# Split-weight ring of the expert-pair phase taken from five slots to four, with the pool engine's partial sums given their own SBUF allocation

A Trainium2 kernel in raw Bass, reviewed for correctness before it was run.

## The reference

~~~python
import jax, jax.numpy as jnp
from jax import lax
import numpy as np
D_MODEL = 1024
BATCH = 1
SEQ = 256
DEPTH = 2
CHUNK = 64
Q_BLOCK = 128
EPS = 1e-6
N_MOD = 6
MLA_HEADS = 8
MLA_NOPE = 64
MLA_ROPE = 32
MLA_V = 64
Q_LORA = 256
KV_LORA = 128
ROPE_BASE = 10000.0
SB_HEADS = 8
SB_HEAD_DIM = 64
MLA_WIDTH = MLA_HEADS * MLA_V
SB_WIDTH = SB_HEADS * SB_HEAD_DIM
MIX_WIDTH = MLA_WIDTH + SB_WIDTH
IN_COLS = Q_LORA + KV_LORA + MLA_ROPE + 3 * SB_WIDTH
SPLIT_POINTS = (Q_LORA, Q_LORA + KV_LORA, Q_LORA + KV_LORA + MLA_ROPE,
                Q_LORA + KV_LORA + MLA_ROPE + SB_WIDTH,
                Q_LORA + KV_LORA + MLA_ROPE + 2 * SB_WIDTH)
D_FF = 2560
N_EXPERTS = 8
TOP_K = 2
D_FF_EXPERT = 3584
N_DENSE = (DEPTH + 1) // 2
N_MOE = DEPTH // 2
kernel_name = 'hymba_mla_stickbreaking_moe_adaln_chunk_causal'
def rms_norm(x, g):
    xf = x.astype(jnp.float32)
    y = xf * lax.rsqrt(jnp.mean(xf * xf, axis=-1, keepdims=True) + EPS)
    return (y * g.astype(jnp.float32)).astype(x.dtype)
def apply_rotary(x, cos, sin):
    half = x.shape[-1] // 2
    x1, x2 = x[..., :half], x[..., half:]
    cos = cos.astype(x.dtype)
    sin = sin.astype(x.dtype)
    return jnp.concatenate([x1 * cos - x2 * sin, x2 * cos + x1 * sin], axis=-1)
def swiglu(x, w_gate, w_up, w_down):
    return (jax.nn.silu(x @ w_gate) * (x @ w_up)) @ w_down
def sweep_query_blocks(q, block_fn):
    b, h, s, dq = q.shape
    nb = s // Q_BLOCK
    qb = jnp.moveaxis(q.reshape(b, h, nb, Q_BLOCK, dq), 2, 0)
    out = lax.map(lambda args: block_fn(args[0], args[1]), (qb, jnp.arange(nb)))
    return jnp.moveaxis(out, 0, 2).reshape(b, h, s, out.shape[-1])
def mla_attention(q, k, v):
    scale = (MLA_NOPE + MLA_ROPE) ** -0.5
    key_chunk = jnp.arange(k.shape[2]) // CHUNK
    def block(qblk, i):
        q_chunk = (i * Q_BLOCK + jnp.arange(Q_BLOCK)) // CHUNK
        allowed = key_chunk[None, :] <= q_chunk[:, None]
        logits = jnp.einsum('bhqd,bhkd->bhqk', qblk, k,
                            preferred_element_type=jnp.float32) * scale
        logits = jnp.where(allowed, logits, -jnp.inf)
        p = jax.nn.softmax(logits, axis=-1)
        return jnp.einsum('bhqk,bhkd->bhqd', p.astype(v.dtype), v)
    return sweep_query_blocks(q, block)
def stick_breaking_attention(q, k, v):
    scale = SB_HEAD_DIM ** -0.5
    key_idx = jnp.arange(k.shape[2])
    def block(qblk, i):
        q_idx = i * Q_BLOCK + jnp.arange(Q_BLOCK)
        strict = key_idx[None, :] < q_idx[:, None]
        z = jnp.einsum('bhqd,bhkd->bhqk', qblk, k,
                       preferred_element_type=jnp.float32) * scale
        log_keep = jnp.where(strict, jax.nn.log_sigmoid(-z), 0.0)
        key_axis = log_keep.ndim - 1
        log_stick = lax.cumsum(log_keep, axis=key_axis, reverse=True) - log_keep
        a = jnp.where(strict, jnp.exp(jax.nn.log_sigmoid(z) + log_stick), 0.0)
        return jnp.einsum('bhqk,bhkd->bhqd', a.astype(v.dtype), v)
    return sweep_query_blocks(q, block)
def token_mixer(h, cos, sin, w_in, g_q_lat, w_uq, g_kv_lat, w_ukv, g_grp_mla, g_grp_sb, w_out):
    b, s, _ = h.shape
    proj = h @ w_in
    c_q, c_kv, k_rope, q_sb, k_sb, v_sb = jnp.split(proj, SPLIT_POINTS, axis=-1)
    q = (rms_norm(c_q, g_q_lat) @ w_uq).reshape(b, s, MLA_HEADS, MLA_NOPE + MLA_ROPE)
    q_nope = q[..., :MLA_NOPE]
    q_rope = apply_rotary(q[..., MLA_NOPE:], cos[:, :, None, :], sin[:, :, None, :])
    kv = (rms_norm(c_kv, g_kv_lat) @ w_ukv).reshape(b, s, MLA_HEADS, MLA_NOPE + MLA_V)
    k_nope, v_mla = kv[..., :MLA_NOPE], kv[..., MLA_NOPE:]
    k_rope = apply_rotary(k_rope, cos, sin)
    q_mla = jnp.concatenate([q_nope, q_rope], axis=-1)
    k_mla = jnp.concatenate(
        [k_nope, jnp.broadcast_to(k_rope[:, :, None, :], (b, s, MLA_HEADS, MLA_ROPE))], axis=-1)
    o_mla = mla_attention(q_mla.transpose(0, 2, 1, 3), k_mla.transpose(0, 2, 1, 3),
                          v_mla.transpose(0, 2, 1, 3))
    o_mla = o_mla.transpose(0, 2, 1, 3).reshape(b, s, MLA_WIDTH)
    def heads(t):
        return t.reshape(b, s, SB_HEADS, SB_HEAD_DIM).transpose(0, 2, 1, 3)
    o_sb = stick_breaking_attention(heads(q_sb), heads(k_sb), heads(v_sb))
    o_sb = o_sb.transpose(0, 2, 1, 3).reshape(b, s, SB_WIDTH)
    merged = jnp.concatenate([rms_norm(o_mla, g_grp_mla), rms_norm(o_sb, g_grp_sb)], axis=-1)
    return merged @ w_out
def moe_swiglu(h, w_router, b_router, w_gate, w_up, w_down):
    b, s, d = h.shape
    t = h.reshape(b * s, d)
    logits = (t @ w_router + b_router).astype(jnp.float32)
    top_vals, top_idx = lax.top_k(logits, TOP_K)
    top_w = jax.nn.softmax(top_vals, axis=-1)
    combine = jnp.sum(jax.nn.one_hot(top_idx, N_EXPERTS, dtype=jnp.float32) * top_w[..., None],
                      axis=1).astype(t.dtype)
    out = jnp.zeros_like(t)
    for e in range(N_EXPERTS):
        out = out + combine[:, e:e + 1] * swiglu(t, w_gate[e], w_up[e], w_down[e])
    return out.reshape(b, s, d)
def setup_inputs(seed: int = 0) -> dict:
    key = jax.random.key(seed)
    ks = jax.random.split(key, 24)
    f32 = jnp.float32
    def nrm(k, shape, scale):
        return jax.random.normal(k, shape, f32) * scale
    def gain(k, shape):
        return 1.0 + 0.1 * jax.random.normal(k, shape, f32)
    offset = jax.random.randint(ks[2], (BATCH, 1), 0, 64) * CHUNK
    positions = (offset + jnp.arange(SEQ, dtype=jnp.int32)[None, :]).astype(jnp.int32)
    return {
        'x': nrm(ks[0], (BATCH, SEQ, D_MODEL), 1.0),
        'c': nrm(ks[1], (BATCH, D_MODEL), 1.0),
        'positions': positions,
        'w_ada': nrm(ks[3], (DEPTH, D_MODEL, N_MOD * D_MODEL), 0.5 * D_MODEL ** -0.5),
        'b_ada': nrm(ks[4], (DEPTH, N_MOD * D_MODEL), 0.02),
        'g_mix': gain(ks[5], (DEPTH, D_MODEL)),
        'g_ffn': gain(ks[6], (DEPTH, D_MODEL)),
        'w_in': nrm(ks[7], (DEPTH, D_MODEL, IN_COLS), D_MODEL ** -0.5),
        'g_q_lat': gain(ks[8], (DEPTH, Q_LORA)),
        'w_uq': nrm(ks[9], (DEPTH, Q_LORA, MLA_HEADS * (MLA_NOPE + MLA_ROPE)), Q_LORA ** -0.5),
        'g_kv_lat': gain(ks[10], (DEPTH, KV_LORA)),
        'w_ukv': nrm(ks[11], (DEPTH, KV_LORA, MLA_HEADS * (MLA_NOPE + MLA_V)), KV_LORA ** -0.5),
        'g_grp_mla': gain(ks[12], (DEPTH, MLA_WIDTH)),
        'g_grp_sb': gain(ks[13], (DEPTH, SB_WIDTH)),
        'w_out': nrm(ks[14], (DEPTH, MIX_WIDTH, D_MODEL), MIX_WIDTH ** -0.5),
        'w_ff_gate': nrm(ks[15], (N_DENSE, D_MODEL, D_FF), D_MODEL ** -0.5),
        'w_ff_up': nrm(ks[16], (N_DENSE, D_MODEL, D_FF), D_MODEL ** -0.5),
        'w_ff_down': nrm(ks[17], (N_DENSE, D_FF, D_MODEL), D_FF ** -0.5),
        'w_router': nrm(ks[18], (N_MOE, D_MODEL, N_EXPERTS), D_MODEL ** -0.5),
        'b_router': nrm(ks[19], (N_MOE, N_EXPERTS), 0.01),
        'w_ex_gate': nrm(ks[20], (N_MOE, N_EXPERTS, D_MODEL, D_FF_EXPERT), D_MODEL ** -0.5),
        'w_ex_up': nrm(ks[21], (N_MOE, N_EXPERTS, D_MODEL, D_FF_EXPERT), D_MODEL ** -0.5),
        'w_ex_down': nrm(ks[22], (N_MOE, N_EXPERTS, D_FF_EXPERT, D_MODEL), D_FF_EXPERT ** -0.5),
        'g_final': gain(ks[23], (D_MODEL,)),
    }
def reference(x, c, positions, w_ada, b_ada, g_mix, g_ffn, w_in, g_q_lat, w_uq, g_kv_lat,
              w_ukv, g_grp_mla, g_grp_sb, w_out, w_ff_gate, w_ff_up, w_ff_down, w_router,
              b_router, w_ex_gate, w_ex_up, w_ex_down, g_final):
    half = MLA_ROPE // 2
    inv_freq = ROPE_BASE ** (-jnp.arange(half, dtype=jnp.float32) / half)
    ang = positions.astype(jnp.float32)[..., None] * inv_freq
    cos, sin = jnp.cos(ang), jnp.sin(ang)
    c_act = jax.nn.silu(c)
    for layer in range(DEPTH):
        mod = c_act @ w_ada[layer] + b_ada[layer]
        shift_m, scale_m, gate_m, shift_f, scale_f, gate_f = [
            m[:, None, :] for m in jnp.split(mod, N_MOD, axis=-1)]
        h = rms_norm(x, g_mix[layer]) * (1.0 + scale_m) + shift_m
        mixed = token_mixer(h, cos, sin, w_in[layer], g_q_lat[layer], w_uq[layer],
                            g_kv_lat[layer], w_ukv[layer], g_grp_mla[layer], g_grp_sb[layer],
                            w_out[layer])
        x = x + gate_m * mixed
        h = rms_norm(x, g_ffn[layer]) * (1.0 + scale_f) + shift_f
        if layer % 2 == 0:
            i = layer // 2
            y = swiglu(h, w_ff_gate[i], w_ff_up[i], w_ff_down[i])
        else:
            i = layer // 2
            y = moe_swiglu(h, w_router[i], b_router[i], w_ex_gate[i], w_ex_up[i], w_ex_down[i])
        x = x + gate_f * y
    return rms_norm(x, g_final)
_drawn_inputs = setup_inputs
def setup_inputs(seed=0):
    import zlib
    import numpy as np
    out = dict(_drawn_inputs(seed))
    spreads = {}
    factors = {'g_q_lat': 3.918, 'b_router': 7.861}
    for name, (base, spread) in spreads.items():
        noise = np.random.default_rng([zlib.crc32(name.encode()), seed]).standard_normal(out[name].shape)
        drawn = base * np.exp(spread * noise) if base else spread * noise
        out[name] = __import__('jax').numpy.asarray(drawn.astype(out[name].dtype))
    for name, factor in factors.items():
        out[name] = (out[name] * factor).astype(out[name].dtype)
    return out
~~~

## The kernel before

This version passed the check below.

Parts that the change does not touch are left out, as marked.

~~~python
import math
from contextlib import ExitStack
from itertools import islice
import numpy as np
import concourse.bass as bass
from concourse import mybir
ALU = mybir.AluOpType
ACT = mybir.ActivationFunctionType
AX = mybir.AxisListType
F32 = mybir.dt.float32
F32R = mybir.dt.float32r
I32 = mybir.dt.int32
U32 = mybir.dt.uint32
P = 128
EPS = 1e-6
CHUNK = 64
MASKED = -1e30
ROPE_BASE = 10000.0
EXP_LN = "natural_log_exp_and_others"
ABSENT = 4096.0
RAW = 7
HALF = 64
SPLIT = 3
PAIR_SPLIT = 5
UNIT = 2048
TURN = (6.28125, float(np.float32(0.0019350051879882812)), float(2 * np.pi - 6.28125 - 0.0019350051879882812))
ROUND = 12582912.0
PI_IN = 3.1415925
def trunk_kernel(nc, x_in, c_in, positions, w_ada, b_ada, g_mix, g_ffn, w_in, g_q_lat, w_uq, g_kv_lat,
                 w_ukv, g_grp_mla, g_grp_sb, w_out, w_ff_gate, w_ff_up, w_ff_down, w_router, b_router,
                 w_ex_gate, w_ex_up, w_ex_down, g_final, out):
    L, D, _ = w_ada.shape
    T = x_in.shape[1]
    G = T // P
    KD = D // P
    QL, KVL = g_q_lat.shape[1], g_kv_lat.shape[1]
    MW, SW = g_grp_mla.shape[1], g_grp_sb.shape[1]
    HD = 64
    H = SW // HD
    QW = w_uq.shape[2] // H
    RO = QW - HD
    RH = RO // 2
    LAT = QL + KVL + RO
    FF = w_ff_gate.shape[2]
    E, FE = w_ex_gate.shape[1], w_ex_gate.shape[3]
    FC, EC = FF // 512, FE // 512
    assert (L, G, KD, H, E) == (2, 2, 8, 8, 8) and MW == H * HD and KVL == P and QL == 2 * P
    stream = []
    ends = {}
    POOL_SUMS = [(0, 6), (0, 7), (0, 8), (1, 10), (1, 11)]
    def end(name, use):
        ends[name] = sum(s[3] == use for s in stream)
    def k_rows(w, half, c0, n):
        return w[half * 512:(half + 1) * 512, c0:c0 + n].rearrange("(k p) n -> p k n", p=P)
    def add_ada(l, c, half):
        use = "pool" if (l, c) in POOL_SUMS else "dve"
        stream.append((k_rows(w_ada[l], half, c * 512, 512), 4, 512, use))
    def add_cols(name, w, c0, n):
        for half in range(2):
            stream.append((k_rows(w, half, c0, n), 4, n, "split"))
        end(name, "split")
    def add_ff(kind, c, half):
        if kind == "down":
            r0 = c * 512 + half * 256
            stream.append((w_ff_down[0][r0:r0 + 256, :].rearrange("(k p) n -> p k n", p=P), 2, 1024, "split"))
        else:
            w = w_ff_gate if kind == "gate" else w_ff_up
            stream.append((k_rows(w[0], half, c * 512, 512), 4, 512, "split"))
        if half == 1:
            end((kind, c), "split")
    def ffn_order(chunks):
        o = []
        for c in range(chunks):
            o += [("gate", c, 0), ("gate", c, 1), ("up", c, 0), ("up", c, 1)]
            if c > 0:
                o += [("down", c - 1, 0), ("down", c - 1, 1)]
        return o + [("down", chunks - 1, 0), ("down", chunks - 1, 1)]
    order = ffn_order(EC)
    ff_order = ffn_order(FC)
    chunks = [(0, c) for c in (0, 2, 1, 3, *range(4, 12))] + [(1, c) for c in (0, 1, 2, 3, 6, 7, 8, 9, 4, 5, 10, 11)]
    IN_FF = range(10, 20)
    ada_units = [(l, c, half) for l, c in chunks for half in range(2)]
    FF_FIRST = 3
    ff_ada = {j: 1 for j in range(FF_FIRST, len(ff_order) - 1) if j % 4}
    ff_ada[FF_FIRST] = 2
    for l in range(L):
        ada = iter(ada_units[8:2 * IN_FF.start] if l == 0 else ada_units[2 * IN_FF.stop:])
        def add_next_ada(n):
            for u in islice(ada, n):
                add_ada(*u)
        def add_half(w, c0, n, half):
            stream.append((k_rows(w, half, c0, n), 4, n, "split"))
        if l == 0:
            for u in ada_units[:4]:
                add_ada(*u)
            add_half(w_in[l], 0, LAT, 0)
            add_half(w_in[l], LAT + 2 * SW, SW, 0)
            add_ada(*ada_units[4])
            add_half(w_in[l], LAT, SW, 0)
            add_ada(*ada_units[5])
            add_half(w_in[l], LAT + SW, SW, 0)
            add_ada(*ada_units[6])
            add_ada(*ada_units[7])
            add_half(w_in[l], 0, LAT, 1)
            end(("lat", l), "split")
            add_half(w_in[l], LAT + 2 * SW, SW, 1)
            end(("v", l), "split")
            add_half(w_in[l], LAT, SW, 1)
            add_next_ada(2)
        else:
            add_cols(("lat", l), w_in[l], 0, LAT)
            add_cols(("v", l), w_in[l], LAT + 2 * SW, SW)
            add_next_ada(1)
            for half in range(2):
                add_half(w_in[l], LAT, SW, half)
                add_next_ada(1)
        end(("q", l), "split")
        stream.append((w_uq[l].rearrange("(k p) n -> p k n", p=P), 2, H * QW, "pe"))
        end(("uq", l), "pe")
        if l == 1:
            add_half(w_in[l], LAT + SW, SW, 0)
            add_next_ada(1)
            stream.append((w_ukv[l].rearrange("(k p) n -> p k n", p=P), 1, 2 * MW, "pe"))
            end(("ukv", l), "pe")
            add_half(w_in[l], LAT + SW, SW, 1)
            end(("k", l), "split")
        else:
            add_half(w_in[l], LAT + SW, SW, 1)
            end(("k", l), "split")
            stream.append((w_ukv[l].rearrange("(k p) n -> p k n", p=P), 1, 2 * MW, "pe"))
            end(("ukv", l), "pe")
            add_next_ada(3)
        for c in range(2):
            for half in range(2):
                add_half(w_out[l], c * 512, 512, half)
                if (c, half) == (0, 0) and l == 0:
                    add_next_ada(1)
                if (c, half) == (1, 0):
                    add_next_ada(4 if l == 0 else 2)
            end(("out", l, c), "split")
        add_next_ada(2)
        if l == 0:
            n_ff = len(stream)
            done = 2 * IN_FF.start
            for j, u in enumerate(ff_order):
                add_ff(*u)
                for _ in range(ff_ada.get(j, 0)):
                    add_ada(*ada_units[done])
                    done += 1
            assert done == 2 * IN_FF.stop
            n_second = len(stream)
    N0 = len(stream)
    split_at = {}
    counts = {"split": 0, "pe": 0, "dve": 0, "pool": 0}
    for n, s in enumerate(stream):
        split_at[n] = counts[s[3]]
        counts[s[3]] += 1
    sums_of_dve = [r for r, c in enumerate(chunks) if c not in POOL_SUMS]
    units_of = {use: [n for n, s in enumerate(stream) if s[3] == use] for use in counts}
    S0 = counts["split"]
    NU = len(order)
    at = {u: j for j, u in enumerate(order)}
    def sb_heads(i):
        return [i, i + 2, i + 4, i + 6] if i < 2 else [4 * ((i - 2) // 2) + (i - 2) % 2 + a for a in (0, 2)]
    assert NU % RAW == 0 and NU % SPLIT == 0
    PAIRS = E // 2
    COLS = 6
    LAST = EC - 1
    TOGETHER = [tuple(range(c, min(c + 2, EC))) for c in range(0, EC, 2)]
    FINAL = len(TOGETHER) - 1
    assert len(TOGETHER) == 4 and len(TOGETHER[FINAL]) == 1
    def body_of(p):
        o = []
        for s, cs in enumerate(TOGETHER):
            n = 2 * len(cs)
            o += [(p, "L", kind, s, i) for kind in ("gate", "up") for i in range(n)]
            if s > 0:
                o += [(p, "S", "down", s - 1, i) for i in range(2 * len(TOGETHER[s - 1]))]
            elif p > 0:
                o += [(p - 1, "S", "down", FINAL, i) for i in range(2)]
            o += [(p, "S", kind, s, i) for kind in ("gate", "up") for i in range(n)]
            o += [(p, "L", "down", s, i) for i in range(n)]
        return o
    body = [body_of(p) for p in range(PAIRS)]
    ROW_ORDER = (0, 2, 1, 3)
    def turned_l(p, s, a):
        return 6 + a if (p, s) == (0, 0) else 3 if s == FINAL else 2 + a
    last_downs = [(PAIRS - 1, "S", "down", FINAL, i) for i in range(2)]
    body[PAIRS - 1] += last_downs
    number = {u: n for n, u in enumerate(u for b in body for u in b)}
    FIRST_BODY, BODY = len(body[0]), len(body[1])
    assert len(number) == E * NU and BODY == 2 * NU and BODY % RAW == 0 and FIRST_BODY == BODY - 2
    def by_row_pairs(v):
        return v.rearrange("p (a q k) -> p a k q", a=2, k=2)
    def in_blocks(v):
        return v.rearrange("p (a k q) -> p a k q", a=2, k=2)
    with ExitStack() as ctx:
        def sb(name, shape, dt=F32, where=None):
            return (where or ctx).enter_context(nc.sbuf_tensor(name, shape, dt))
        def sem(name):
            return ctx.enter_context(nc.semaphore(name))
        bank = [ctx.enter_context(nc.psum_tensor(f"bank{i}", [P, 512], F32)) for i in range(8)]
        raw = sb("raw", [P, RAW, UNIT])
        w_hi = sb("w_hi", [P, SPLIT, UNIT], F32R)
        w_lo = sb("w_lo", [P, SPLIT, UNIT], F32R)
        unused = ExitStack()
        pool_sum = sb("pool_sum", [P, 6, 512], where=unused)
        unused.close()
        fifth_hi = sb("fifth_hi", [P, UNIT], F32R)
        fifth_lo = sb("fifth_lo", [P, UNIT], F32R)
        x = sb("x", [P, G, D])
        y = sb("y", [P, G, D])
        mixed = ExitStack()
        sel_s = sb("sel_s", [P, G, P], where=mixed)
        sel_ts = sb("sel_ts", [P, T], F32R, where=mixed)
        mixed.close()
        gate_m = sb("gate_m", [P, D])
        gate_f = sb("gate_f", [P, D])
        early = ExitStack()
        q_t = sb("q_t", [QW, H, T], where=early)
        k_t = sb("k_t", [QW, H, T], where=early)
        early.close()
        late = ExitStack()
        more_hi = sb("more_hi", [P, UNIT], F32R, where=late)
        more_lo = sb("more_lo", [P, UNIT], F32R, where=late)
        late.close()
        h_hi = sb("h_hi", [P, KD, T], F32R)
        h_lo = sb("h_lo", [P, KD, T], F32R)
        ident = sb("ident", [P, P])
        ones = sb("ones", [P, P])
        from_here = sb("from_here", [P, P])
        before = sb("before", [P, P])
        strict = sb("strict", [P, T])
        chunked = sb("chunked", [P, T])
        shift = sb("shift", [P, P], F32R)
        slot_no = sb("slot_no", [P, P])
        cols1 = sb("cols1", [P, P])
        cols2 = sb("cols2", [P, 32])
        mod = sb("mod", [P, L, 2, 2, KD])
        modt = sb("modt", [P, 2, KD])
        squares = sb("squares", [P, 4])
        rstd = sb("rstd", [P, 4])
        cos2 = sb("cos2", [P, G, 1, RO])
        sin2 = sb("sin2", [P, G, 1, RO])
        summed = ExitStack()
        g_low = sb("g_low", [P, 2, 512], F32R, where=summed)
        u_low = sb("u_low", [P, 2, 512], F32R, where=summed)
        summed.close()
        ring_sum = sb("ring_sum", [P, 2, 512])
        final_gain = sb("final_gain", [P, D])
        wr = sb("wr", [P, KD, E])
        br = sb("br", [P, E])
        over = ExitStack()
        lat = sb("lat", [P, G, LAT], where=over)
        lat_t = sb("lat_t", [P, 3, T], where=over)
        v_sb = sb("v_sb", [P, G, SW], where=over)
        q_sbt = sb("q_sbt", [P, 4, T], where=over)
        k_sbt = sb("k_sbt", [P, 4, T], where=over)
        v_mla = sb("v_mla", [P, G, MW], where=over)
        probs = sb("probs", [P, 2, 512], where=over)
        probs_t = sb("probs_t", [P, 2, 512], where=over)
        neg_max = sb("neg_max", [P, 2 * H], where=over)
        sums = sb("sums", [P, 2 * H], where=over)
        recip = sb("recip", [P, 2 * H], where=over)
        rot = sb("rot", [P, 2, G, H, RO], where=over)
        rot_a, rot_b = rot[:, 0], rot[:, 1]
        sticks = rot[:, :, :, :, :].rearrange("p i g h c -> p i (g h c)")
        here = ExitStack()
        q_tok = sb("q_tok", [P, G, H, QW], where=here)
        k_tok = sb("k_tok", [P, G, H, QW], where=here)
        here.close()
        sub = ExitStack()
        zm = sb("zm", [P, 3, 512], where=sub)
        keep = sb("keep", [P, 4, 512], where=sub)
        sub.close()
        hf = sb("hf", [P, KD, T], where=over)
        over.close()
        ffn = ExitStack()
        act = sb("act", [P, 4, T], where=ffn)
        a_hi = sb("a_hi", [P, 2, 4, T], F32R, where=ffn)
        a_lo = sb("a_lo", [P, 2, 4, T], F32R, where=ffn)
        norm_only = ExitStack()
        hfn = sb("hfn", [P, KD, T], where=norm_only)
        norm_only.close()
        ff_sum = sb("ff_sum", [P, len(IN_FF), 512], where=ffn)
        ffn.close()
        moe = ExitStack()
        general = ExitStack()
        acc = sb("acc", [P, G, D], where=general)
        general.close()
        routed = ExitStack()
        ys_hi = sb("ys_hi", [P, D], F32R, where=routed)
        ys_lo = sb("ys_lo", [P, D], F32R, where=routed)
        routed.close()
        hfm = sb("hfm", [P, KD, T], where=moe)
        e_act = sb("e_act", [P, 2, 512], where=moe)
        e_hi = sb("e_hi", [P, 8, P], F32R, where=moe)
        e_lo = sb("e_lo", [P, 8, P], F32R, where=moe)
        f_pack = sb("f_pack", [P, 8, P], F32R, where=moe)
        gs_pack = sb("gs_pack", [P, KD, P], F32R, where=moe)
        hg_hi = sb("hg_hi", [P, KD, P], F32R, where=moe)
        hg_lo = sb("hg_lo", [P, KD, P], F32R, where=moe)
        scattered = ExitStack()
        gated_row = sb("gated_row", [P, 4, 512], where=scattered)
        scattered.close()
        ye_hi = sb("ye_hi", [P, D], F32R, where=moe)
        ye_lo = sb("ye_lo", [P, D], F32R, where=moe)
        sel = sb("sel", [P, G, P], where=moe)
        sel_t = sb("sel_t", [P, T], F32R, where=moe)
        logits = sb("logits", [P, G, E], where=moe)
        top = sb("top", [P, G, 8], where=moe)
        topi = sb("topi", [P, G, 8], U32, where=moe)
        topf = sb("topf", [P, G, 8], where=moe)
        hot = sb("hot", [P, G, 2, E], where=moe)
        tw = sb("tw", [P, G, 4], where=moe)
        chosen = sb("chosen", [P, G, E], where=moe)
        comb = sb("comb", [P, G, E], where=moe)
        place = sb("place", [P, 2 * E + 1, COLS], where=moe)
        order_i = sb("order_i", [P, E], I32, where=moe)
        now = sb("now", [P, 4], where=moe)
        now_s = sb("now_s", [P, 4], where=moe)
        w_slot = sb("w_slot", [P, 2], where=moe)
        w_before = sb("w_before", [P, G], where=moe)
        full = sb("full", [P, 1], where=moe)
        full_i = sb("full_i", [P, 1], I32, where=moe)
        moe.close()
        pre = ExitStack()
        rows1 = sb("rows1", [P, P], where=pre)
        rows2 = sb("rows2", [P, P], where=pre)
        pos_i = sb("pos_i", [P, G], I32, where=pre)
        pos_f = sb("pos_f", [P, G], where=pre)
        freq = sb("freq", [P, RH], where=pre)
        ang = sb("ang", [P, G, RH], where=pre)
        turns = sb("turns", [P, 2, G, RH], where=pre)
        rest = sb("rest", [P, 2, G, RH], where=pre)
        trig = sb("trig", [P, 2, G, RH], where=pre)
        pre.close()
        unit_in = [sem(f"unit_in{i}") for i in range(RAW)]
        c_first = sem("c_first"); small_in = sem("small_in"); pos_in = sem("pos_in"); x_in_s = sem("x_in_s")
        bias_in = sem("bias_in"); router_in = sem("router_in"); final_in = sem("final_in")
        hi_done = sem("hi_done"); lo_done = sem("lo_done")
        split_used = sem("split_used"); plain_used = sem("plain_used")
        consts = sem("consts"); c_silu = sem("c_silu"); cols_tp = sem("cols_tp"); cols_done = sem("cols_done")
        angles = sem("angles"); trig_done = sem("trig_done"); trig2 = sem("trig2")
        early_mod = sem("early_mod"); late_rows = sem("late_rows"); pool_turn = sem("pool_turn")
        vec_used = sem("vec_used"); pool_sums = sem("pool_sums"); pool_terms = sem("pool_terms"); crossed = sem("crossed"); mod_done = sem("mod_done"); gate_done = sem("gate_done")
        sq_done = sem("sq_done"); var_done = sem("var_done"); rstd_done = sem("rstd_done"); y_done = sem("y_done")
        h_tp = sem("h_tp"); hf_done = sem("hf_done"); h_done = sem("h_done")
        lat_done = sem("lat_done"); vsb_done = sem("vsb_done"); qk_done = sem("qk_done")
        z_ready = sem("z_ready"); zm_done = sem("zm_done"); ln_done = sem("ln_done"); keep_done = sem("keep_done")
        cs_ready = sem("cs_ready"); w_done = sem("w_done"); stick_done = sem("stick_done"); pv_done = sem("pv_done")
        osb_done = sem("osb_done")
        latn_done = sem("latn_done"); lat_tp = sem("lat_tp"); latt_done = sem("latt_done")
        kv_act = sem("kv_act"); qtok_done = sem("qtok_done"); vmla_done = sem("vmla_done"); qkrot_done = sem("qkrot_done")
        qk_tp = sem("qk_tp"); qt_act = sem("qt_act"); qt_dve = sem("qt_dve")
        s_ready = sem("s_ready"); max_done = sem("max_done"); p_done = sem("p_done"); p_tp = sem("p_tp")
        pt_done = sem("pt_done"); mpv_done = sem("mpv_done"); omla_done = sem("omla_done")
        first_part = sem("first_part")
        quarter_done = sem("quarter_done"); x_done = sem("x_done")
        silu_done = sem("silu_done"); a_done = sem("a_done")
        hfm_last = sem("hfm_last"); lg_ready = sem("lg_ready")
        rd_done = sem("rd_done"); re_done = sem("re_done"); ch_done = sem("ch_done"); pos_ready = sem("pos_ready")
        place_done = sem("place_done"); order_ready = sem("order_ready"); shift_ready = sem("shift_ready")
        gate_kept = sem("gate_kept"); up_kept = sem("up_kept"); gate_added = sem("gate_added"); up_added = sem("up_added"); fsilu = sem("fsilu")
        fact_done = sem("fact_done"); f_tp = sem("f_tp"); fhi_done = sem("fhi_done"); flo_done = sem("flo_done")
        sell_done = sem("sell_done"); sels_done = sem("sels_done"); now_done = sem("now_done")
        ym_tp = sem("ym_tp"); ym_done = sem("ym_done")
        hgl_ready = sem("hgl_ready"); hgl_high = sem("hgl_high"); hgl_done = sem("hgl_done")
        hgs_ready = sem("hgs_ready"); hgs_high = sem("hgs_high"); hgs_done = sem("hgs_done")
        tl_ready = sem("tl_ready"); tl_done = sem("tl_done"); ts_ready = sem("ts_ready"); ts_done = sem("ts_done")
        esilu = sem("esilu"); ea_done = sem("ea_done")
        e_tp = sem("e_tp"); ehi_done = sem("ehi_done"); elo_done = sem("elo_done")
        yel_done = sem("yel_done"); yll_done = sem("yll_done"); yes_done = sem("yes_done"); yls_done = sem("yls_done")
        sc_ready = sem("sc_ready"); acc_done = sem("acc_done"); row_added = sem("row_added"); row_gated = sem("row_gated")
        fin_acc = sem("fin_acc"); fin_x = sem("fin_x"); fin_y = sem("fin_y")
        x_sel = sem("x_sel"); x_hg_ready = sem("x_hg_ready"); x_high = sem("x_high"); x_hg = sem("x_hg")
        x_sw_tp = sem("x_sw_tp"); x_sw = sem("x_sw"); x_silu = sem("x_silu"); x_ea = sem("x_ea"); x_tp = sem("x_tp")
        x_ehi = sem("x_ehi"); x_elo = sem("x_elo"); x_ye = sem("x_ye"); x_yl = sem("x_yl"); x_sc = sem("x_sc")
        x_acc = sem("x_acc"); x_now = sem("x_now"); x_zero = sem("x_zero"); x_added = sem("x_added")
        out_done = sem("out_done")
        act_own = sem("act_own"); dve_own = sem("dve_own"); pool_own = sem("pool_own")
        ONE_LAYER = 3
        block = ctx.enter_context(nc.Block())
        def unit_view(n):
            _, k, cols, _ = stream[n]
            return raw[:, n % RAW, 0:k * cols].rearrange("p (k n) -> p k n", k=k)
        pair_hi = [w_hi[:, i, :] for i in range(SPLIT)] + [more_hi[:, :], fifth_hi[:, :]]
        pair_lo = [w_lo[:, i, :] for i in range(SPLIT)] + [more_lo[:, :], fifth_lo[:, :]]
        def unit_wait(eng, n):
            eng.wait_ge(unit_in[n % RAW], 16 * (n // RAW + 1))
        @block.sync
        def _(sp):
            def wait_freed(old):
                use, count = stream[old][3], split_at[old] + 1
                if use == "split":
                    sp.wait_ge(lo_done, count)
                elif use == "pe":
                    sp.wait_ge(plain_used, count)
                elif use == "dve":
                    sp.wait_ge(vec_used, count)
                else:
                    sp.wait_ge(pool_sums, 4 * count)
            def load(n):
                if n >= RAW:
                    old = n - RAW
                    wait_freed(old)
                sp.dma_start(unit_view(n), stream[n][0]).then_inc(unit_in[n % RAW], 16)
            sp.dma_start(rows2[0:8, :], c_in.rearrange("b (r p) -> (b r) p", p=P)).then_inc(c_first, 16)
            for n in range(2):
                load(n)
            sp.dma_start(x[:, :, :], x_in[0].rearrange("(g p) d -> p g d", p=P)).then_inc(x_in_s, 16)
            bias = lambda l, part: b_ada[l:l + 1, part * D:(part + 1) * D].to_broadcast([P, D])
            for n in range(2, N0):
                if n == 17:
                    for part, t in ((2, gate_m), (5, gate_f)):
                        sp.dma_start(t[:, :], bias(0, part)).then_inc(bias_in, 16)
                if n == n_ff + 8:
                    sp.wait_ge(x_done, 4)
                    sp.dma_start(gate_m[:, :], bias(1, 2)).then_inc(bias_in, 16)
                if n == n_second + RAW + 1:
                    sp.wait_ge(x_done, 8)
                    sp.dma_start(gate_f[:, :], bias(1, 5)).then_inc(bias_in, 16)
                load(n)
            def load_expert_unit(n, kind, c, half, e):
                slot = n % RAW
                if kind == "down":
                    r0 = c * 512 + half * 256
                    src = w_ex_down[0, bass.ds(e, 1), r0:r0 + 256, :].rearrange("o (p k) n -> p (o k) n", p=P)
                    dst = raw[:, slot, :].rearrange("p (k n) -> p k n", k=2)
                else:
                    w = w_ex_gate if kind == "gate" else w_ex_up
                    src = w[0, bass.ds(e, 1), half * 512:(half + 1) * 512, c * 512:(c + 1) * 512].rearrange(
                        "o (k p) n -> p (o k) n", p=P)
                    dst = raw[:, slot, :].rearrange("p (k n) -> p k n", k=4)
                sp.dma_start(dst, src).then_inc(unit_in[slot], 16)
            def load_wide_unit(n, kind, s, i, e):
                slot = n % RAW
                w = w_ex_gate if kind == "gate" else w_ex_up
                src = w[0, bass.ds(e, 1), i * 256:(i + 1) * 256, s * 1024:(s + 1) * 1024].rearrange(
                    "o (k p) n -> p (o k) n", p=P)
                sp.dma_start(raw[:, slot, :].rearrange("p (k n) -> p k n", k=2), src).then_inc(unit_in[slot], 16)
            def load_pair_unit(n, kind, s, i, e):
                if kind == "down":
                    load_expert_unit(n, kind, TOGETHER[s][i // 2], i % 2, e)
                elif s == FINAL:
                    load_expert_unit(n, kind, LAST, i, e)
                else:
                    load_wide_unit(n, kind, s, i, e)
            sp.dma_start(wr[:, :, :], w_router[0].rearrange("(k p) e -> p k e", p=P)).then_inc(router_in, 16)
            sp.dma_start(br[:, :], b_router[0:1, :].to_broadcast([P, E])).then_inc(router_in, 16)
            def expert_at(q, least):
                sp.wait_ge(order_ready, 2)
                return sp.value_load(order_i[0:1, bass.ds(q, 1)], min_val=least, max_val=E - 1)
            narrow = []
            for n, (_, who, kind, s, i) in enumerate(body[0]):
                if n < RAW:
                    wait_freed(N0 + n - RAW)
                else:
                    sp.wait_ge(lo_done, S0 + n - RAW + 1)
                if who == "S" and not narrow:
                    narrow.append(expert_at(1, 1))
                load_pair_unit(N0 + n, kind, s, i, 0 if who == "L" else narrow[0])
            with sp.Fori(1, PAIRS) as p:
                wide, narrow, old = expert_at(p * 2, 1), expert_at(p * 2 + 1, 1), expert_at(p * 2 - 1, 1)
                for j, (q, who, kind, s, i) in enumerate(body[1]):
                    sp.wait_ge(lo_done, p * BODY + (S0 + FIRST_BODY - BODY + j - RAW + 1))
                    load_pair_unit(N0 + FIRST_BODY + j, kind, s, i, old if q == 0 else wide if who == "L" else narrow)
            narrow = expert_at(2 * PAIRS - 1, 1)
            for u in last_downs:
                sp.wait_ge(lo_done, S0 + number[u] - RAW + 1)
                load_pair_unit(N0 + number[u], "down", FINAL, u[4], narrow)
            sp.wait_ge(up_added, PAIRS * EC)
            sp.dma_start(final_gain[:, :], g_final.rearrange("(o d) -> o d", o=1).to_broadcast([P, D])).then_inc(final_in, 16)
            sp.wait_ge(place_done, 1)
            more = sp.value_load(full_i[0:1, 0:1])
            with sp.If(more > P):
                with sp.Fori(0, E) as q:
                    e = expert_at(q, 0)
                    for j, (kind, c, half) in enumerate(order):
                        sp.wait_ge(lo_done, q * NU + (S0 + E * NU + j - RAW + 1))
                        load_expert_unit(N0 + j, kind, c, half, e)
            for g in range(G):
                sp.wait_ge(fin_y, g + 1)
                sp.dma_start(out[0, g * P:(g + 1) * P, :], y[:, g, :]).then_inc(out_done, 16)
            sp.wait_ge(out_done, 16 * G)
        @block.gpsimd
        def _(pool):
            n = 0
            for t in (ident, from_here, before, chunked, strict, ones, slot_no):
                if t is slot_no:
                    pool.iota(t[:, :], pattern=[[1, P]], base=0, channel_multiplier=0,
                              allow_small_or_imprecise_dtypes=True).then_inc(pool_own, 1)
                else:
                    pool.memset(t[:, :], 1.0 if t in (ones, from_here, before) else 0.0).then_inc(pool_own, 1)
                n += 1
            for i in range(RH):
                f = float(np.float32(np.power(np.float32(ROPE_BASE), np.float32(-i / RH))))
                pool.memset(freq[:, i:i + 1], f).then_inc(pool_own, 1)
# ... lines 499 to 538 left out
            for j, n in enumerate(units_of["pool"]):
# ... lines 540 to 542 left out
                for k in range(4):
                    ck = cols2[:, 4 * half + k:4 * half + k + 1]
                    if half == 0 and k == 0:
                        ins = pool.tensor_scalar(pool_sum[:, i, :], w[:, k, :], ck, None, ALU.mult)
                    else:
                        done = 8 * i + 4 * half + k
                        pool.wait_ge(pool_sums, done)
                        pool.tensor_scalar(pool_sum[:, 5, :], w[:, k, :], ck, None, ALU.mult).then_inc(pool_terms, 1)
                        pool.wait_ge(pool_terms, done - i)
                        ins = pool.tensor_tensor(pool_sum[:, i, :], pool_sum[:, i, :], pool_sum[:, 5, :], ALU.add)
                    ins.then_inc(pool_sums, 1)
        @block.scalar
        def _(act_e):
# ... lines 556 to 560 left out
            def hi(s):
                n = units_of["split"][s]
                words = stream[n][1] * stream[n][2]
                unit_wait(act_e, n)
                if s >= SPLIT:
                    act_e.wait_ge(split_used, s - SPLIT + 1)
                act_e.activation(w_hi[:, s % SPLIT, 0:words], raw[:, n % RAW, 0:words], ACT.Copy).then_inc(hi_done, 1)
            def rstd_of(m, n):
                act_e.wait_ge(var_done, m + 1)
# ... lines 570 to 584 left out
            def pair_hi_of(n):
                hi_of(n, pair_hi[n % PAIR_SPLIT], 16 * ((N0 + n) // RAW + 1), S0 + max(n - PAIR_SPLIT + 1, 0))
            with nc.allow_non_contiguous_dma(reason="256 positions, one to a partition"):
                act_e.dma_start(pos_i[:, :], positions[0].rearrange("(g p) -> p g", p=P)).then_inc(pos_in, 16)
# ... lines 589 to 910 left out
            def rest_of_expert(q):
# ... lines 912 to 917 left out
                for j, u in enumerate(order):
                    kind, c, half = u
                    hi_of(j, w_hi[:, j % SPLIT, :], q * (16 * NU // RAW) + 16 * ((N0 + E * NU + j) // RAW + 1),
                          q * NU + (S0 + E * NU + max(j - SPLIT + 1, 0)))
                    if u == ("gate", 0, 0):
                        for i in range(2):
# ... lines 924 to 953 left out
        def _(dve):
# ... lines 955 to 959 left out
            def lo(s):
                n = units_of["split"][s]
                words = stream[n][1] * stream[n][2]
                dve.wait_ge(hi_done, s + 1)
                dve.tensor_tensor(w_lo[:, s % SPLIT, 0:words], raw[:, n % RAW, 0:words],
                                  w_hi[:, s % SPLIT, 0:words].bitcast(F32), ALU.subtract).then_inc(lo_done, 1)
            nsq = [0]
            def variance(cols):
# ... lines 968 to 1065 left out
            for l in range(L):
                m = ONE_LAYER * l
                RM = 4 if l == 0 else IN_FF.stop
# ... lines 1069 to 1279 left out
            def pair_lo_of(n):
                i = n % PAIR_SPLIT
                lo_of(n, pair_hi[i], pair_lo[i], S0 + n + 1)
            pair_lo_of(0)
            dve.wait_ge(h_tp, 4 * L * ONE_LAYER)
# ... lines 1285 to 1555 left out
            def rest_of_expert(q):
# ... lines 1557 to 1566 left out
                for j, u in enumerate(order):
                    kind, c, half = u
                    lo_of(j, w_hi[:, j % SPLIT, :], w_lo[:, j % SPLIT, :], q * NU + (S0 + E * NU + j + 1))
                    if u == ("gate", 0, 0):
                        for i in range(2):
# ... lines 1572 to 1617 left out
        def _(pe):
# ... lines 1619 to 1629 left out
            def across(r, b, c0=None, fresh=True):
# ... lines 1631 to 1633 left out
                else:
                    i = POOL_SUMS.index(chunks[r])
                    pe.wait_ge(pool_sums, 8 * i + 8)
                    src = pool_sum[:, i, :]
                if c0 is None:
                    last = mm(bank[b][:, :], ones[:, :], src, start=True, stop=True)
# ... lines 1640 to 1645 left out
            def split_unit():
                n = units_of["split"][s[0]]
                _, k, cols, _ = stream[n]
                sl = s[0] % SPLIT
                s[0] += 1
                pe.wait_ge(lo_done, s[0])
                f = lambda w: w[:, sl, 0:k * cols].rearrange("p (k n) -> p k n", k=k)
                return f(w_hi), f(w_lo)
            def transposes(m, ready):
                pe.wait_ge(y_done, ready)
# ... lines 1656 to 1719 left out
            for l in range(L):
                m = ONE_LAYER * l
                RM = 4 if l == 0 else IN_FF.stop
# ... lines 1723 to 2006 left out
            def pair(p):
                def unit(u):
                    n = number[u]
                    pe.wait_ge(hi_done, S0 + n + 1)
                    k = 4 if u[3] == FINAL and u[2] != "down" else 2
                    f = lambda w: w[n % PAIR_SPLIT].rearrange("p (k n) -> p k n", k=k)
                    return f(pair_hi), f(pair_lo)
                def low_parts(u):
                    pe.wait_ge(lo_done, S0 + number[u] + 1)
# ... lines 2016 to 2215 left out
            def rest_of_expert(q):
                def unit(u):
                    j = at[u]
                    pe.wait_ge(lo_done, q * NU + (S0 + E * NU + j + 1))
                    sl = j % SPLIT
                    k = 2 if u[0] == "down" else 4
                    f = lambda w: w[:, sl, :].rearrange("p (k n) -> p k n", k=k)
                    return f(w_hi), f(w_lo)
                def into(kind, c, b):
                    for half in range(2):
# ... lines 2226 to 2279 left out
_INS = ["x", "c", "positions", "w_ada", "b_ada", "g_mix", "g_ffn", "w_in", "g_q_lat", "w_uq", "g_kv_lat", "w_ukv",
        "g_grp_mla", "g_grp_sb", "w_out", "w_ff_gate", "w_ff_up", "w_ff_down", "w_router", "b_router", "w_ex_gate",
        "w_ex_up", "w_ex_down", "g_final"]
def kernel(**inputs):
# ... lines 2284 to 2287 left out
    for name in _INS:
        a = np.ascontiguousarray(inputs[name])
        arrays[f"in_{name}"] = a
        args.append(nc.dram_tensor(f"in_{name}", a.shape, mybir.dt.from_np(a.dtype), kind="ExternalInput").ap())
    shape = inputs["x"].shape
    out = nc.dram_tensor("out_trunk", shape, F32, kind="ExternalOutput").ap()
# ... lines 2294 to 2297 left out
~~~

## The change

The expert-pair phase splits each streamed weight unit into a high and a low fp32r part, held in a ring of slots. This version runs that ring with four slots: the three of `w_hi`/`w_lo` and the overlaid `more_hi`/`more_lo`. The `fifth_hi`/`fifth_lo` pair is dropped, so `pool_sum` no longer shares its bytes with a later buffer and gets plain storage of its own. This saves 4 KiB per partition and removes one lifetime overlay.

~~~diff
--- before.py
+++ after.py
@@ -20,9 +20,9 @@
 ABSENT = 4096.0
 RAW = 7
 HALF = 64
 SPLIT = 3
-PAIR_SPLIT = 5
+PAIR_SPLIT = 4
 UNIT = 2048
 TURN = (6.28125, float(np.float32(0.0019350051879882812)), float(2 * np.pi - 6.28125 - 0.0019350051879882812))
 ROUND = 12582912.0
 PI_IN = 3.1415925
@@ -202,13 +202,9 @@
         bank = [ctx.enter_context(nc.psum_tensor(f"bank{i}", [P, 512], F32)) for i in range(8)]
         raw = sb("raw", [P, RAW, UNIT])
         w_hi = sb("w_hi", [P, SPLIT, UNIT], F32R)
         w_lo = sb("w_lo", [P, SPLIT, UNIT], F32R)
-        unused = ExitStack()
-        pool_sum = sb("pool_sum", [P, 6, 512], where=unused)
-        unused.close()
-        fifth_hi = sb("fifth_hi", [P, UNIT], F32R)
-        fifth_lo = sb("fifth_lo", [P, UNIT], F32R)
+        pool_sum = sb("pool_sum", [P, 6, 512])
         x = sb("x", [P, G, D])
         y = sb("y", [P, G, D])
         mixed = ExitStack()
         sel_s = sb("sel_s", [P, G, P], where=mixed)
@@ -383,10 +379,10 @@
         block = ctx.enter_context(nc.Block())
         def unit_view(n):
             _, k, cols, _ = stream[n]
             return raw[:, n % RAW, 0:k * cols].rearrange("p (k n) -> p k n", k=k)
-        pair_hi = [w_hi[:, i, :] for i in range(SPLIT)] + [more_hi[:, :], fifth_hi[:, :]]
-        pair_lo = [w_lo[:, i, :] for i in range(SPLIT)] + [more_lo[:, :], fifth_lo[:, :]]
+        pair_hi = [w_hi[:, i, :] for i in range(SPLIT)] + [more_hi[:, :]]
+        pair_lo = [w_lo[:, i, :] for i in range(SPLIT)] + [more_lo[:, :]]
         def unit_wait(eng, n):
             eng.wait_ge(unit_in[n % RAW], 16 * (n // RAW + 1))
         @block.sync
         def _(sp):
~~~

## The check

The check is the build for the chip, then a run in the instruction-level simulator with its race detector on. The run must end, and the outputs must be finite and agree with the reference within bounds. The ways it can end:

A. it passes
B. a data race: two accesses to the same memory (SBUF, PSUM or DRAM) that nothing orders, a PSUM bank conflict among them
C. a semaphore race: a wait that different increments can meet, or an increment or clear that is not ordered with a wait and can change what the wait sees
D. deadlock or hang: instructions wait on each other for ever, whether the build finds the cycle, the simulator stops, or the run times out
E. NaN or inf turns up in an output or on the way
F. wrong values: finite, but they differ from the reference by more than the check allows
G. a read of memory that was never written or still holds another tile's data, or an access out of bounds
H. the build refuses the kernel: no space, an operand or instruction that the hardware rules do not allow, or a check of the builder such as low-precision accumulation
I. the chip stops the program with an error

## The review, before the run

**Space and layout.** Before, `pool_sum` (6·512·4 = 12 KiB) was closed and overlaid by `fifth_hi` and `fifth_lo` (16 KiB together). Now only the 12 KiB remain, so everything allocated later moves down by 4 KiB. The later overlays (`mixed`, `early`/`late`, `summed`, `over`, `ffn`, `moe`) are relative to the running stack position and keep their mutual layout. No dtype, shape or alignment changes. Nothing shown still names `fifth_*`.

**`pool_sum`.** The pool engine writes it under `pool_sums`/`pool_terms`. PE reads it after `pe.wait_ge(pool_sums, 8 * i + 8)`. With private bytes it cannot meet a later split write, so one hazard disappears and none is added.

**Ring indices.** All three engines take the slot from the same constant. ACT uses `pair_hi[n % PAIR_SPLIT]`, DVE uses `i = n % PAIR_SPLIT`, and PE uses `w[n % PAIR_SPLIT]`. Both lists now have 3 + 1 = 4 entries, so indices 0 to 3 are in range. No engine keeps a stale 5 in the lines shown.

**Reuse of a slot.** ACT waits for `S0 + max(n - PAIR_SPLIT + 1, 0)`. Given that `hi_of` applies this to `split_used`, as the matching `hi` does:
- Units 0 to 3 wait for S0, so every earlier split unit is finished.
- Unit 4 waits for S0+1, so unit 0 has left slot 0.
- Unit 7 waits for S0+4, so unit 3 has left `more_hi`.

The low part follows from `hi_done` at S0+n+1, which already stands behind that release. PE waits for `hi_done`, then for `lo_done`, before it uses each half. The waits only become stricter, and the increments are the same.

**The `more_hi` overlay.** It lies over `q_t`/`k_t` and `h_hi`/`h_lo`. Its first pair-phase write is unit 3 in both versions, behind the same S0 count. Later writes come at units 7, 11 and so on instead of 8, 13 and so on; each waits for the unit that previously used the slot. The first moment at which the overlay is destroyed does not move.

**Loop arithmetic.** EC = 7 gives NU = 42, FIRST_BODY = 82 and BODY = 84, with 336 pair units in all. The SP loop depends on RAW only (84 % 7 = 0), and its freeing waits use `lo_done`, not the split ring. PE's `pair(p)` takes its unit from `number[u]`, so slots are resolved when the kernel is built. Even if the body were looped, 84 % 4 = 0, whereas the passing version had 84 % 5 = 4.

**Leaving the phase.** `rest_of_expert` returns to `SPLIT`. Its first three units wait for S0 + E·NU, the release of all 336 units, so `w_hi` cannot be overwritten early.

**Progress, the place of least trust.** One fewer slot makes ACT's unit 4 wait for PE to release unit 0. Unit 0 needs the gathered tokens of the first expert, which need routing and some ACT evacuations. If ACT issued the split of unit 4 before those evacuations, five slots would run and four would hang.

The visible DVE code issues only `pair_lo_of(0)` before `dve.wait_ge(h_tp, 4 * L * ONE_LAYER)`, which suggests a short lookahead. ACT's call order is not shown.

In steady state the widest natural group is the four units of one kind in a two-chunk step. Four slots hold all of them even if PE ran every high part before any low part. A block on the split parts alone would need PE to demand unit n's high part while still holding n−4.

Dependent work sits well spaced. An L chunk's downs follow all the S gate and up units, eight of them or four in the last step. S downs come after the next step's L gate and up units.

**Numerics.** The same products are formed from the same high and low parts. No accumulation order depends on the slot. PSUM use is untouched.

Chances: A 0.82, B 0.03, C 0.01, D 0.10, E 0.005, F 0.015, G 0.01, H 0.005, I 0.005.

Forecast: A

## The result

The version passed the check.

## An earlier try

An earlier version of this change failed with a data race:

~~~text
RaceCondition: Single-core race (core 0)
WRITE(y) without proper synchronization with prior op WRITE(pool_sum) which is Pool instruction #96, but this WRITE is only synchronized with Pool instructions through #58.
Prior Instruction I-1632 :  PL TensorScalarPtr wait:S[pool_sums]>=19 out=[dt.float32@pool_sum_set+2560:[[3072, 128], [1, 512]]] in=[dt.float32@raw_set+3584:[[14336, 128], [1, 512]], dt.float32@cols2_set+3:[[32, 128], [1, 1]]] op0=AluOpType.mult reverse0=False op1=AluOpType.bypass reverse1=False apply_transpose=False is_tensor_scalar_addr=False is_scalar_tensor_tensor=False is_tensor_tensor_scan=False negate_second_output=False  update:S[pool_terms]++1
Current Instruction I-4359 : DVE TensorCopy wait:S[pv_done]>=6 out=[dt.float32@y_set+512:[[2048, 128], [1, 512]]] in=[dt.float32@bank2_set:[[512, 128], [1, 512]]]  update:S[osb_done]++1
~~~

From that version to this one:

~~~diff
--- before.py
+++ after.py
@@ -197,21 +197,19 @@
     with ExitStack() as ctx:
         def sb(name, shape, dt=F32, where=None):
             return (where or ctx).enter_context(nc.sbuf_tensor(name, shape, dt))
         def sem(name):
             return ctx.enter_context(nc.semaphore(name))
         bank = [ctx.enter_context(nc.psum_tensor(f"bank{i}", [P, 512], F32)) for i in range(8)]
         raw = sb("raw", [P, RAW, UNIT])
         w_hi = sb("w_hi", [P, SPLIT, UNIT], F32R)
         w_lo = sb("w_lo", [P, SPLIT, UNIT], F32R)
-        unused = ExitStack()
-        pool_sum = sb("pool_sum", [P, 6, 512], where=unused)
-        unused.close()
+        pool_sum = sb("pool_sum", [P, 6, 512])
         x = sb("x", [P, G, D])
         y = sb("y", [P, G, D])
         mixed = ExitStack()
         sel_s = sb("sel_s", [P, G, P], where=mixed)
         sel_ts = sb("sel_ts", [P, T], F32R, where=mixed)
         mixed.close()
         gate_m = sb("gate_m", [P, D])
         gate_f = sb("gate_f", [P, D])
         early = ExitStack()
~~~

## Which parts matter

Each of these was run through the same check:

- the change without its part at lines 24 to 24 (from `PAIR_SPLIT = 5`) of the kernel before: was refused by the build ("IndexError: list index out of range /   line 550, in trunk_kernel: @block.scalar /   line 895, in _: pair(p)")
- the change without its part at lines 206 to 210 (from `unused = ExitStack()`) of the kernel before: passed the check

## Why

**Storage of the pool sums decides this case.** `pool_sum = sb("pool_sum", [P, 6, 512])` takes 6·512·4 = 12 KiB per partition and now lives in the outer `ctx`. The next allocations, `x` and `y` of 2·1024·4 = 8 KiB each, therefore start after it.

In the earlier try the fifth slot was gone, but `pool_sum` was still opened in `unused` and closed at once. `x` then took its first 8 KiB and `y` began under row 4. The race message fits this byte for byte:
- `pool_sum_set+2560` is row 5, the scratch row, at byte 10240.
- `y_set+512` is at 8192 + 2048 = 10240.

The Pool instruction waits for `S[pool_sums]>=19`. With `done = 8 * i + 4 * half + k` that is i = 2, half 0, k = 3, the partial sum of chunk `(0, 8)`. The other side is a DVE copy out of PSUM into `y` behind `pv_done`. It was ordered with Pool only through instruction #58, and the Pool write was #96. With private bytes this pair needs no order.

**What the old overlay did.** `fifth_hi` and `fifth_lo` (16 KiB) were a ring slot, and they also covered the 12 KiB released by `unused.close()` and so kept `x` and `y` away. The run that kept this old block and changed only the other two parts passed. There the fifth buffers are not in the ring lists, yet they still hold the space. So a private `pool_sum` is one layout that passes; another that passed keeps a buffer that nothing uses over those bytes.

**Constant and lists go together.** `pair_hi` and `pair_lo` now hold three `w_hi`/`w_lo` slots plus `more_hi`/`more_lo`, which makes four. Keeping `PAIR_SPLIT = 5` made `n % PAIR_SPLIT` reach 4, and the build stopped with `IndexError: list index out of range` in ACT's `pair(p)`. Had the lists been longer than the constant, some slot would simply have stayed idle (not run).

**Reuse of a ring slot.** ACT's release count, `S0 + max(n - PAIR_SPLIT + 1, 0)`, uses the same constant as its slot index. Unit 4 waits for S0 + 1, the release of unit 0, whose slot it takes. DVE follows through `S0 + n + 1`, and PE indexes with the same `n % PAIR_SPLIT`. A wait left at distance five with indices modulo four would have let ACT overwrite unit 0 one release too early (not run).

**The shared `more_hi` bytes.** `q_t`, `more_hi` and `h_hi` lie at one base, as do `k_t`, `more_lo` and `h_lo`. Unit 3 is the first to write there with either ring size, behind S0, so the change does not bring that write forward.

**Progress.** ACT may now run at most four unreleased units ahead. A two-chunk step has four wide units of one kind, and they just fit. The run ended, so the path it took holds no cycle at four slots.

**Space.** The fixed part shrinks from 16 to 12 KiB, and later buffers keep their layout relative to one another.

**Not settled.** The ACT and PE bodies of `pair` are mostly left out, so how much slack the ring has is not shown. Three slots were not run. The message also does not say whether rows 0 to 3 over `x` would have been reported next.

## On a chip

The pass does not show what a ring one slot shorter costs in speed; nothing shown measures it. The GPSIMD page of the Trainium skill says that consecutive Pool instructions are not a barrier between its cores. The code's waits on `pool_sums` and `pool_terms` cover the chain through the scratch row, and no run on a chip is shown.

## The review in hindsight

The forecast of A was right. The deciding step was to size the allocations: "`pool_sum` (6·512·4 = 12 KiB) was closed and overlaid by `fifth_hi` and `fifth_lo`", followed by "With private bytes it cannot meet a later split write". The earlier try confirms that this was the dangerous place. The check that both lists have four entries, so that "indices 0 to 3 are in range", is confirmed by the `IndexError` of the run that kept five.

One gap remains, in the account of the change and not in its verdict. The review saw only the split writes as possible partners of `pool_sum`. It noted that later buffers move down by 4 KiB, but not that the fifth buffers had been keeping `x` and `y` off the released bytes. The lines `x = sb("x", [P, G, D])` and `y = sb("y", [P, G, D])` directly below show it: once the fifth buffers are removed, something must keep `x` and `y` off the bytes that Pool still writes, and the private allocation does so.

The review gave its least trust to progress with four slots and kept 0.10 there. The parts that could close that question are left out, so the reserve was fair.

## What to carry to other kernels

When a buffer that overlays a released allocation is removed, look at what the allocator places there next, and compute byte offsets against every live user of the old bytes. A buffer can be needed only for the space it fills, as the race of the earlier try and the passing run with the unused fifth buffers show together. When a ring's size changes, check that the constant, the length of each slot list and the reuse wait all derive from the same number.
